# A change to a kernel

A Trainium2 kernel in Tile. Each change is traced through the code before it is run; then its result is given, and at the end why.

## The inputs

From the reference program:

~~~python
D_MODEL = 2048
BATCH = 1
SEQ = 512
DEPTH = 1
N_META = 16
BLOCK = 128
N_PAD = BLOCK - N_META
WINDOW = 128
ATT_HEADS = 16
ATT_KV_HEADS = 4
ATT_GROUP = ATT_HEADS // ATT_KV_HEADS
ATT_HEAD_DIM = D_MODEL // 32
ATT_WIDTH = ATT_HEADS * ATT_HEAD_DIM
ATT_KV_WIDTH = ATT_KV_HEADS * ATT_HEAD_DIM
ML_HEADS = 4
ML_V_DIM = D_MODEL // 8
ML_QK_DIM = ML_V_DIM // 2
ML_WIDTH = ML_HEADS * ML_V_DIM
ML_QK_WIDTH = ML_HEADS * ML_QK_DIM
CONV_WIDTH = 4
GATE_SOFTCAP = 15.0
IN_SIZES = (ATT_WIDTH, ATT_KV_WIDTH, ATT_KV_WIDTH,
            ML_QK_WIDTH, ML_QK_WIDTH, ML_WIDTH,
            ML_WIDTH, ML_HEADS, ML_HEADS)
IN_COLS = sum(IN_SIZES)
MIX_WIDTH = ATT_WIDTH + ML_WIDTH
D_FF = 4 * D_MODEL
N_BUCKETS = 32
MAX_DISTANCE = 128
EPS = 1e-6
NEG = -1e30
kernel_name = "hymba_swa_sink_mlstm_sqrelu"
_drawn_inputs = setup_inputs
def setup_inputs(seed: int = 0) -> dict:
    key = jax.random.key(seed)
    ks = jax.random.split(key, 16)
    f32 = jnp.float32
    nrm = lambda k, shape, s: jax.random.normal(k, shape, f32) * s
    return {
        "x": nrm(ks[0], (BATCH, SEQ, D_MODEL), 1.0),
        "meta_tokens": nrm(ks[1], (N_META, D_MODEL), 1.0),
        "w_in": nrm(ks[2], (DEPTH, D_MODEL, IN_COLS), D_MODEL ** -0.5),
        "conv_w": nrm(ks[3], (DEPTH, CONV_WIDTH, 2 * ML_QK_WIDTH), CONV_WIDTH ** -0.5),
        "conv_b": nrm(ks[4], (DEPTH, 2 * ML_QK_WIDTH), 0.01),
        "b_igate": nrm(ks[5], (DEPTH, ML_HEADS), 0.1),
        "b_fgate": jnp.linspace(3.0, 6.0, ML_HEADS, dtype=f32)[None] + nrm(ks[6], (DEPTH, ML_HEADS), 0.1),
        "attn_sinks": nrm(ks[7], (DEPTH, ATT_HEADS), 0.5),
        "rel_bias": nrm(ks[8], (N_BUCKETS, ATT_HEADS), 0.5),
        "mh_norm": 1.0 + nrm(ks[9], (DEPTH, ML_WIDTH), 0.02),
        "w_out": nrm(ks[10], (DEPTH, MIX_WIDTH, D_MODEL), MIX_WIDTH ** -0.5),
        "norm_mix": 1.0 + nrm(ks[11], (DEPTH, D_MODEL), 0.02),
        "norm_mlp": 1.0 + nrm(ks[12], (DEPTH, D_MODEL), 0.02),
        "w_up": nrm(ks[13], (DEPTH, D_MODEL, D_FF), D_MODEL ** -0.5),
        "w_down": nrm(ks[14], (DEPTH, D_FF, D_MODEL), D_FF ** -0.5),
        "norm_final": 1.0 + nrm(ks[15], (D_MODEL,), 0.02),
    }
def setup_inputs(seed=0):
    import zlib
    import numpy as np
    out = dict(_drawn_inputs(seed))
    spreads = {}
    factors = {'conv_b': 64.0,
     'b_igate': 25.133,
     'attn_sinks': 185.72,
     'mh_norm': 64.652,
     'norm_mix': 4.198,
     'norm_mlp': 10.885,
     'norm_final': 20.753}
    for name, (base, spread) in spreads.items():
        noise = np.random.default_rng([zlib.crc32(name.encode()), seed]).standard_normal(out[name].shape)
        drawn = base * np.exp(spread * noise) if base else spread * noise
        out[name] = __import__('jax').numpy.asarray(drawn.astype(out[name].dtype))
    for name, factor in factors.items():
        out[name] = (out[name] * factor).astype(out[name].dtype)
    return out
~~~

## The kernel

This version passes the check below. Parts that the changes do not touch are left out, as marked.

~~~python
import math
from contextlib import ExitStack
import numpy as np
import concourse.bass as bass
import concourse.tile as tile
from concourse import mybir
from concourse._compat import with_exitstack
F32 = mybir.dt.float32
F32R = mybir.dt.float32r
AF = mybir.ActivationFunctionType
ALU = mybir.AluOpType
PSUM = bass.MemoryType.PSUM
DRAM = bass.MemoryType.DRAM
P = 128
D = 2048
KT = D // P
SEQ = 512
NB = SEQ // P
META = 16
TOK = META + SEQ
HALF = TOK // 2
HEADS = 16
KV = 4
GRP = 4
HD = 64
MH = 4
MV = 256
FF = 8192
NBUCKET = 32
MAXDIST = 128
EPS = 1e-6
NEG = -1e30
NA0 = 4
WARM = 5
NQ = FF // P // 2
HTOK = SEQ // 2
NS_ = 3
MAN = {mybir.EngineType.PE}
ORDER = (0, 1, 3, 4, 6, 5, 2)
VL = 384
VM = 144
Q0, K0, V0, MQ0, MK0, MV0, MO0, G0 = 0, 1024, 1280, 1536, 2048, 2560, 3584, 4608
C_GMIX, C_GMLP, C_MH, C_CW, C_CB, C_SINK, C_GB, C_II = 0, 16, 32, 40, 72, 80, 96, 104
C_ID, C_TRI, C_MASK, C_ONE = 112, 240, 368, 496
C_N = 624
def q_columns():
    cols = []
    for ct in range(8):
        p, g = divmod(ct, GRP)
        for half in range(2):
            h = (2 * p + half) * GRP + g
            cols += list(range(h * HD, (h + 1) * HD))
    return np.array(cols)
def distance_onehot():
    exact = NBUCKET // 2
    d = np.arange(256)
    ratio = np.maximum(d, exact).astype(np.float32) / np.float32(exact)
    large = exact + (
        np.log(ratio) / np.float32(math.log(MAXDIST / exact)) * np.float32(NBUCKET - exact)
    ).astype(np.int32)
    bucket = np.where(d < exact, d, np.minimum(large, NBUCKET - 1))
    oh = np.zeros((P, VL + VM), np.float32)
    for i in range(VL):
        dist = i - 127
        oh[bucket[dist] if 0 <= dist < 128 else NBUCKET, i] = 1.0
    for i in range(VM):
        oh[bucket[i], VL + i] = 1.0
    return oh
@with_exitstack
def hybrid_layer(ctx, tc, io, out):
    nc = tc.nc
    pe, act, dve, pool, sync = nc.tensor, nc.scalar, nc.vector, nc.gpsimd, nc.sync
    cpool = ctx.enter_context(tc.tile_pool(name="cpool", bufs=1))
    wpool = ctx.enter_context(tc.tile_pool(name="wpool", bufs=3))
    xpool = ctx.enter_context(tc.tile_pool(name="xpool", bufs=1))
    gps = ctx.enter_context(tc.tile_pool(name="gps", bufs=4, space=PSUM))
    aps = ctx.enter_context(tc.tile_pool(name="aps", bufs=4, space=PSUM))
    dpool = ctx.enter_context(tc.tile_pool(name="dpool", bufs=1, space=DRAM))
    def bank(shape=(P, 512)):
        return gps.tile(list(shape), F32, tag="g", name="g")
    def abank(shape=(P, 512)):
        return aps.tile(list(shape), F32, tag="a", name="a")
    def xslot(i, shape):
        return xpool.tile(list(shape), F32R, tag=f"s{i}", name=f"s{i}")
    cst = cpool.tile([P, C_N], F32, name="cst")
# ... lines 86 to 93 left out
    mhalf = cpool.tile([P, 8], F32, name="mhalf")
    pool.memset(mhalf[:], -0.5)
    def split(dst_hi, dst_lo, src):
        act.copy(dst_hi, src)
        dve.tensor_tensor(out=dst_lo, in0=src, in1=dst_hi.bitcast(F32), op=ALU.subtract)
    def raw_tile():
        return wpool.tile([P, 2048], F32, tag="raw", name="raw", bufs=2)
    def hi_lo():
        hi = wpool.tile([P, 1024], F32R, tag="whi", name="whi")
        lo = wpool.tile([P, 1024], F32R, tag="wlo", name="wlo")
        return hi, lo
    def units(src):
        raw = raw_tile()
        sync.dma_start(out=raw[:], in_=src)
        for u in range(2):
            hi, lo = hi_lo()
            split(hi[:], lo[:], raw[:, u * 1024 : (u + 1) * 1024])
            yield hi, lo
    def rsqrt_mean(ssq, n, name, width, eps=None):
        v = cpool.tile([P, width], F32, name=name)
        if eps is None:
            pool.tensor_scalar(out=v[:], in0=ssq, scalar1=1.0 / n, scalar2=EPS, op0=ALU.mult, op1=ALU.add)
        else:
            pool.tensor_scalar(out=v[:], in0=ssq, scalar1=1.0 / n, scalar2=None, op0=ALU.mult)
            pool.tensor_tensor(out=v[:], in0=v[:], in1=eps, op=ALU.add)
        pool.tensor_tensor(out=v[:], in0=v[:], in1=mhalf[:, :width], op=ALU.pow)
        return v
    b1 = ExitStack()
    bpool = b1.enter_context(tc.tile_pool(name="bpool", bufs=1))
    qa = [bpool.tile([P, GRP, SEQ], F32, name=f"qa{p}") for p in range(2)]
    mq = bpool.tile([P, MH, SEQ], F32, name="mq")
    mk = bpool.tile([P, MH, TOK], F32, name="mk")
    rbc = bpool.tile([P, TOK], F32, name="rbc")
    xh, xl = [None] * KT, [None] * KT
    wtile = iter(range(64))
    def gemm_wide(bank=bank):
        ps = [bank((P, HALF)) for _ in range(2)]
        for u, (hi, lo) in enumerate(units(io["w1"][next(wtile)])):
# ... lines 132 to 141 left out
    def gemm_real():
        ps = bank()
        for u, (hi, lo) in enumerate(units(io["w1"][next(wtile)])):
            for j in range(8):
                kt = 8 * u + j
                wh, wl = hi[:, j * P : (j + 1) * P], lo[:, j * P : (j + 1) * P]
                xhr, xlr = xh[kt][:, META:], xl[kt][:, META:]
                pe.matmul(ps[:], wh, xhr, start=kt == 0, stop=False)
                pe.matmul(ps[:], wh, xlr, start=False, stop=False)
                pe.matmul(ps[:], wl, xhr, start=False, stop=kt == KT - 1)
        return ps
    groups = [(0, 1), (1, 1)] + [(k, 2) for k in range(2, KT, 2)]
    with tc.tile_pool(name="a0", bufs=1) as a0:
        ps0 = [bank() for _ in range(NA0)]
        warm = a0.tile([P, 256], F32, name="warm", tag="dg")
        dve.memset(warm[:], 0.0)
        act.copy(mhalf[:, :1], mhalf[:, 1:2])
        for _ in range(WARM):
            pe.matmul(ps0[0][:, :256], warm[:, :P], warm[:], start=True, stop=True)
        ssq = cpool.tile([P, NB + 1], F32, name="ssq")
        pool.memset(ssq[:], 1.0)
        def square_sums(b):
            n = P if b < NB else META
            xt = a0.tile([P, D], F32, name="xtok", bufs=2)
            sync.dma_start(out=xt[:n], in_=io["x"][b * P : (b + 1) * P] if b < NB else io["meta"])
            act.activation(xt[:n], xt[:n], AF.Square, accum_out=ssq[:n, b : b + 1])
        for k0, kn in groups:
            xr = a0.tile([P, kn, TOK], F32, name=f"xr{k0}")
# ... lines 170 to 200 left out
        dg = a0.tile([P, NB + 1, P], F32, name="dg", tag="dg")
# ... lines 202 to 210 left out
        rb = a0.tile([P, HEADS], F32, name="rb")
# ... lines 212 to 214 left out
        oh = a0.tile([P, VL + VM], F32, name="oh")
        sync.dma_start(out=oh[:], in_=io["oh"])
        vec = a0.tile([HEADS, VL + VM], F32, name="vec")
# ... lines 218 to 221 left out
        vdram = dpool.tile([HEADS, VL + VM], F32, name="vdram")
        sync.dma_start(out=vdram[:], in_=vec[:])
    def evac_q(ps, ct):
        p, g = divmod(ct, GRP)
        dve.scalar_tensor_tensor(
            out=qa[p][:, g], in0=ps[:], scalar=HD**-0.5, in1=rbc[:, META:], op0=ALU.mult, op1=ALU.mult
        )
    for ct in range(NA0):
        evac_q(ps0[ct], ct)
    def scale_rows(dst, ps):
        for s in range(2):
            sl = slice(s * HALF, (s + 1) * HALF)
            dve.tensor_tensor(out=dst[:, sl], in0=ps[s][:], in1=rbc[:, sl], op=ALU.mult)
    attn = ExitStack()
    apool = attn.enter_context(tc.tile_pool(name="apool", bufs=1, reuse_waits="tile"))
    vtok = apool.tile([P, NB, KV * HD], F32, name="vtok")
    vm = [apool.tile([P, KV * HD], F32, name=f"vm{i}") for i in range(2)]
    kz = {}
    def k_tile(p, ps):
        ks = apool.tile([P, TOK], F32, name="ks", tag="kv_t", bufs=1)
        scale_rows(ks, ps)
        for half in range(2):
            z = apool.tile([P, 832], F32, name=f"kz{p}{half}", tag=f"kz{half}", bufs=2)
# ... lines 245 to 252 left out
    def v_tile(p):
        ps = gemm_wide()
        vs = apool.tile([P, TOK], F32, name="vs", tag="kv_t", bufs=1)
        vx = apool.tile([P, 240], F32, name="vx", tag="pt", bufs=4)
# ... lines 257 to 269 left out
    def load_bias(p):
        b0 = apool.tile([P, 2 * GRP, 144], F32, name="b0")
        bb = apool.tile([P, 2 * GRP, 272], F32, name="bb")
        h0 = 2 * p * GRP
        W = VL + VM
        base = vdram[:]
        def win(off, pstep, n):
            return bass.AP(
                tensor=base.tensor, offset=base.offset + h0 * W + off,
                ap=[[pstep, P], [W, 2 * GRP], [1, n]],
            )
# ... lines 281 to 285 left out
    def attend(p, n):
# ... lines 287 to 290 left out
        for half in range(2):
            kv = 2 * p + half
            pr = apool.tile([P, GRP, width], F32, name="pr", tag="pr", bufs=2)
            st = apool.tile([P, 5, GRP], F32, name="st", tag="st", bufs=4)
# ... lines 295 to 324 left out
        for ci, (c0, v) in enumerate(chunks):
            pts = []
            for half in range(2):
# ... lines 328 to 330 left out
                pt = apool.tile([P, GRP * P], F32, name="pt", tag="pt", bufs=4)
# ... lines 332 to 343 left out
    def conv_tile(c):
        ps = gemm_wide()
        r = bpool.tile([P, TOK + 3], F32, name="cr", tag="cr", bufs=2)
        y = bpool.tile([P, TOK], F32, name="cy", tag="cy", bufs=1)
# ... lines 348 to 369 left out
    NS = NB + 1
    gt = {}
    def gate_tile():
        gr = bpool.tile([P, KT * 8], F32, name="gr")
        gw = bpool.tile([P, KT, 16], F32R, name="gw")
# ... lines 375 to 378 left out
        ps = [bank((P, HALF)) for _ in range(2)]
        for kt in range(KT):
# ... lines 381 to 386 left out
        g16 = bpool.tile([16, TOK], F32, name="g16", tag="cy", bufs=1)
# ... lines 388 to 390 left out
        tp = abank((P, NS, 8))
# ... lines 392 to 395 left out
        G = bpool.tile([P, NS, 8], F32, name="G")
# ... lines 397 to 404 left out
        def small(name):
            return bpool.tile([P, NS, MH], F32, name=name)
        li, lf, t1, t2, z, z2, acc = (small(f"gt{i}") for i in range(7))
# ... lines 408 to 431 left out
        b_, cb, wc, eb = (bpool.tile([P, NS * MH], F32, name=n) for n in ("gb_", "gcb", "gwc", "geb"))
# ... lines 433 to 439 left out
    def open_mlstm(mpool):
        ml["pool"] = mpool
        ml["v"] = mpool.tile([P, NB, MH, MV + 1], F32, name="mv1")
        ml["vm"] = mpool.tile([META, MH, MV + 1], F32, name="mvm")
        ml["C"] = mpool.tile([P, MH, MV + 1], F32, name="C")
        dve.memset(ml["v"][:, :, :, MV:], 1.0)
        dve.memset(ml["vm"][:, :, MV:], 1.0)
    def mv_tile(c):
        h, half = divmod(c, 2)
        ps = gemm_wide()
        vs = ml["pool"].tile([P, TOK], F32, name="mvs", bufs=1)
        scale_rows(vs, ps)
        t = abank((P, NB, P))
        for b in range(NB):
            pe.transpose(t[:, b], vs[:, META + b * P : META + (b + 1) * P], ident)
        act.copy(ml["v"][:, :, h, half * P : (half + 1) * P], t[:])
        t = abank((META, P))
        pe.transpose(t[:], vs[:, :META], ident)
        act.copy(ml["vm"][:, h, half * P : (half + 1) * P], t[:])
    def state_update(s):
# ... lines 460 to 464 left out
        kw = ml["pool"].tile([P, MH, P], F32, name="kw", bufs=1)
        v = ml["vm"] if s == 0 else ml["v"][:, s - 1]
        C = ml["C"]
# ... lines 468 to 480 left out
    def mlstm_block(n):
# ... lines 482 to 485 left out
        db = mp.tile([P, MH, P], F32, name="db", bufs=1)
# ... lines 487 to 493 left out
        e = mp.tile([P, MH, P], F32, name="e", bufs=1)
        qs = mp.tile([P, MH, P], F32, name="qs", bufs=1)
# ... lines 496 to 507 left out
        num = mp.tile([P, MH, MV + 1], F32, name="num", bufs=1)
        st = mp.tile([P, 3, MH], F32, name="mst", bufs=2)
        junk = mp.tile([P, MV], F32, name="mjunk", bufs=1)
# ... lines 511 to 542 left out
    def hm_raw(c):
        h, half = divmod(c, 2)
        return mk[:, h, META:] if half else mq[:, h]
    def mo_evac(c, ps):
        g = ml["pool"].tile([P, SEQ], F32, name=f"mo{c}")
        dve.tensor_tensor(out=g[:], in0=ps[:], in1=rbc[:, META:], op=ALU.mult)
        act.activation(g[:], g[:], AF.Sigmoid)
        return g
# ... lines 551 to 560 left out
    for c in range(8):
        conv_tile(c)
        if c < NB:
            attend(1, c)
    attn.close()
    mls = ExitStack()
    open_mlstm(mls.enter_context(tc.tile_pool(name="mpool", bufs=1, reuse_waits="tile")))
    for c in range(8):
# ... lines 569 to 571 left out
    for c in range(8):
        gates.append(mo_evac(c, gemm_real()))
        if c < NB:
            mlstm_block(c)
    ah, al = [None] * KT, [None] * KT
    for kt in range(KT):
        ah[kt], al[kt] = xslot(2 * kt, (P, SEQ)), xslot(2 * kt + 1, (P, SEQ))
        if kt < 8:
            src = qa[kt // GRP][:, kt % GRP]
        else:
            c = kt - 8
            src = gates[c][:]
            dve.scalar_tensor_tensor(
                out=src, in0=hm_raw(c), scalar=mhn[:, c : c + 1], in1=src, op0=ALU.mult, op1=ALU.mult
            )
        split(ah[kt][:], al[kt][:], src)
    mls.close()
    b1.close()
    NJ = 4
    KQ = KT // 2
    hdram = dpool.tile([NB, P, D], F32, name="hdram")
    fdram = [dpool.tile([P, 4 * HTOK], F32, name=f"fd{i}") for i in range(NQ)]
    ssh = cpool.tile([P, NB, NJ], F32, name="ssh")
    def square_sum(junk, b, j, src):
        act.activation(junk, src, AF.Square, accum_out=ssh[:, b, j : j + 1])
    def tok_gemm(ps, stat, hi, lo, kts, first, last):
        for j, kt in enumerate(kts):
            wh, wl = hi[:, j * 512 : (j + 1) * 512], lo[:, j * 512 : (j + 1) * 512]
            for b in range(NB):
                a, c = stat(kt, b)
                pe.matmul(ps[b][:], a, wh, start=kt == first, stop=False)
                pe.matmul(ps[b][:], a, wl, start=False, stop=False)
                pe.matmul(ps[b][:], c, wh, start=False, stop=kt == last)
    def mix_stat(kt, b):
        t = slice(b * P, (b + 1) * P)
        return ah[kt][:, t], al[kt][:, t]
    b2s = ExitStack()
    b2 = b2s.enter_context(tc.tile_pool(name="b2", bufs=1, reuse_waits="tile"))
    yh, yl = {}, {}
    for j in range(NJ):
        for p in range(7):
            if j < 2:
                yh[p, j] = b2.tile([P, 2, HTOK], F32R, name=f"yh{p}_{j}")
                yl[p, j] = b2.tile([P, 2, HTOK], F32R, name=f"yl{p}_{j}")
    def sum_tile():
        return b2.tile([P, 1024], F32, name="s", tag="s", bufs=NS_)
    NC = 8
    FK = FF // P // NC
    FQ = FK // 2
    fq = {}
    def f_parts(i, src):
        s0 = i % (FQ + 2) * 4
        fq[i] = [[xslot(s0 + 2 * h + n, (P, 2, HTOK)) for n in range(2)] for h in range(2)]
        src = src.rearrange("p (a b c) -> p a b c", a=2, b=2)
        for h, (a, a2) in enumerate(fq[i]):
            split(a[:], a2[:], src[:, h])
    def up_quad(quad):
        raws = []
        for i in range(2):
            if quad % 2:
                raw = b2b.tile([P, 2048], F32, name=f"raw{i}")
            else:
                raw = raw_tile()
            sync.dma_start(out=raw[:], in_=io["w3"][quad, i])
            raws.append(raw)
        x11, x12 = raws[0][:, :1024], raws[0][:, 1024:]
        x22, x21 = raws[1][:, :1024], raws[1][:, 1024:]
        s1, s2, s3, s4 = (sum_tile() for _ in range(4))
        nb = abank if quad % 2 else bank
        pa, pb, pc = (nb((P, 2, HTOK)) for _ in range(3))
        pd = nb((P, HTOK))
        def operand(src):
            w = hi_lo()
            split(w[0][:], w[1][:], src)
            return w
        def product(p, w, out, q0=0, q1=KQ):
            for q in range(q0, q1):
                wh, wl = (t[:, q * P : (q + 1) * P] for t in w)
                ah_, al_ = yh[p, q // 2][:, q % 2], yl[p, q // 2][:, q % 2]
                pe.matmul(out, wh, ah_, start=q == 0, stop=False)
                pe.matmul(out, wh, al_, start=False, stop=False)
                pe.matmul(out, wl, ah_, start=False, stop=q == KQ - 1)
        pp2, pp6 = pa[:, 1], pd[:]
        def w_sum(dst, in0, in1, op):
            dve.tensor_tensor(out=dst[:], in0=in0, in1=in1, op=op)
        if quad == 0:
            pp2, pp6 = pp6, pp2
            w_sum(s1, x21, x22, ALU.add)
            w_sum(s2, s1[:], x11, ALU.subtract)
            w_sum(s4, x12, s2[:], ALU.subtract)
            early = [(p, operand(src), o) for p, src, o in ((0, x11, pa[:, 0]), (1, x12, pp2), (2, s4[:], pc[:, 1]))]
            yield
            product(*early[0], 0, 2)
            yield
            for (p, w, o), q0 in zip(early, (2, 0, 0)):
                product(p, w, o, q0, KQ - 2)
            yield
            for p, w, o in early:
                product(p, w, o, KQ - 2, KQ)
            product(4, operand(s1[:]), pb[:, 1])
            product(3, operand(x22), pc[:, 0])
            w_sum(s3, x11, x21, ALU.subtract)
            product(6, operand(s3[:]), pb[:, 0])
            product(5, operand(s2[:]), pp6)
        else:
            product(0, operand(x11), pa[:, 0])
            product(1, operand(x12), pp2)
            product(3, operand(x22), pc[:, 0])
            w_sum(s1, x21, x22, ALU.add)
            w_sum(s2, s1[:], x11, ALU.subtract)
            product(4, operand(s1[:]), pb[:, 1])
            w_sum(s3, x11, x21, ALU.subtract)
            product(6, operand(s3[:]), pb[:, 0])
            w_sum(s4, x12, s2[:], ALU.subtract)
            product(5, operand(s2[:]), pp6)
            product(2, operand(s4[:]), pc[:, 1])
        if quad == NQ - 1:
            for i in range(0, FQ, 2):
                raw = raw_tile()
                for u in range(2):
                    part = raw[:, u * 1024 : (u + 1) * 1024]
                    sync.dma_start(out=part, in_=fdram[i + u][:])
                    f_parts(i + u, part)
        d = b2b.tile([P, 4, HTOK], F32, name="d", bufs=2)
        sb = b2b.tile([P, HTOK], F32, name="sb")
        u2 = b2b.tile([P, 1, HTOK], F32, name="u2")
        u = b2b.tile([P, 2, HTOK], F32, name="u")
        act.copy(sb[:], pa[:, 0])
        dve.tensor_tensor(out=d[:, 0], in0=sb[:], in1=pp2, op=ALU.add)
        dve.tensor_tensor(out=u2[:, 0], in0=sb[:], in1=pp6, op=ALU.add)
        dve.tensor_tensor(out=u[:], in0=u2[:].to_broadcast([P, 2, HTOK]), in1=pb[:], op=ALU.add)
        dve.tensor_tensor(out=d[:, 3], in0=u[:, 0], in1=pb[:, 1], op=ALU.add)
        dve.tensor_tensor(out=d[:, 1:3], in0=u[:], in1=pc[:], op=ALU.add)
        act.activation(d[:], d[:], AF.Relu)
        act.activation(d[:], d[:], AF.Square)
        act.dma_start(out=fdram[quad][:], in_=d[:].rearrange("p a b -> p (a b)"))
    first_quad = up_quad(0)
    with tc.tile_pool(name="b2a", bufs=1, reuse_waits="tile") as b2a:
        for j in range(NJ):
            cols = slice(j * 512, (j + 1) * 512)
            ps = [bank() for _ in range(NB)]
            hs = []
            for r in range(4):
                for u, (hi, lo) in enumerate(units(io["w2"][j, r])):
                    k0 = 4 * r + 2 * u
                    tok_gemm(ps, mix_stat, hi, lo, (k0, k0 + 1), 0, KT - 1)
                hs.append(b2a.tile([P, 512], F32, name=f"hs{r}", bufs=2))
                sync.dma_start(out=hs[r][:], in_=io["x"][r * P : (r + 1) * P, cols])
                if j > 0:
                    pool.tensor_scalar(
                        out=hs[r][:], in0=hs[r][:], scalar1=sc[:, r : r + 1], scalar2=1.0, op0=ALU.mult, op1=ALU.mult
                    )
            y = b2a.tile([P, 4, SEQ], F32, name="y")
            if j == 0:
                for b in range(NB):
                    dve.tensor_tensor(out=hs[b][:], in0=ps[b][:], in1=hs[b][:], op=ALU.add)
                    square_sum(y[:, 3], b, j, hs[b][:])
                sc = rsqrt_mean(ssh[:, :, 0], 512, "sc", NB)
                for b in range(NB):
                    dve.tensor_scalar(
                        out=hs[b][:], in0=hs[b][:], scalar1=sc[:, b : b + 1], scalar2=None, op0=ALU.mult
                    )
                epss = cpool.tile([P, NB], F32, name="epss")
                pool.tensor_tensor(out=epss[:], in0=sc[:], in1=sc[:], op=ALU.mult)
                pool.tensor_tensor(out=ssh[:, :, 0], in0=ssh[:, :, 0], in1=epss[:], op=ALU.mult)
                pool.tensor_scalar(out=epss[:], in0=epss[:], scalar1=EPS, scalar2=None, op0=ALU.mult)
            else:
                for b in range(NB):
                    dve.scalar_tensor_tensor(
                        out=hs[b][:], in0=ps[b][:], scalar=sc[:, b : b + 1], in1=hs[b][:], op0=ALU.mult, op1=ALU.add
                    )
            for b in range(NB):
                sync.dma_start(out=hdram[b, :, cols], in_=hs[b][:])
            ts = [abank((P, NB, P)) for _ in range(4)]
            def transposes(i, bs):
                for b in bs:
                    pe.transpose(ts[i][:, b], hs[b][:, i * P : (i + 1) * P], ident)
            if j == NJ - 1:
                with tc.manual_schedule(engines=MAN):
                    next(first_quad)
                    for i in range(4):
                        transposes(i, (0, 1))
                    next(first_quad)
                    for i in range(4):
                        transposes(i, (2, 3))
                    next(first_quad)
            else:
                for i in range(4):
                    transposes(i, range(NB))
            for i in range(4):
                kt = 4 * j + i
                src = ts[i][:].rearrange("p a b -> p (a b)")
                act.activation(y[:, i], src, AF.Copy, scale=gmlp[:, kt : kt + 1])
            if j >= 2:
                for i, p in enumerate(ORDER):
                    yh[p, j] = xslot(4 * i + 2 * (j - 2), (P, 2, HTOK))
                    yl[p, j] = xslot(4 * i + 2 * (j - 2) + 1, (P, 2, HTOK))
            y11, y12 = y[:, 0:2, :HTOK], y[:, 0:2, HTOK:]
            y21, y22 = y[:, 2:4, :HTOK], y[:, 2:4, HTOK:]
            t1, t2, t4 = (b2a.tile([P, 2, HTOK], F32, name=f"t{i}")[:] for i in range(3))
            t3 = y12
            split(yh[0, j][:], yl[0, j][:], y11)
            split(yh[1, j][:], yl[1, j][:], y21)
            split(yh[2, j][:], yl[2, j][:], y22)
            dve.tensor_tensor(out=t1, in0=y12, in1=y11, op=ALU.subtract)
            dve.tensor_tensor(out=t2, in0=y22, in1=t1, op=ALU.subtract)
            dve.tensor_tensor(out=t4, in0=y21, in1=t2, op=ALU.subtract)
            dve.tensor_tensor(out=t3, in0=y22, in1=y12, op=ALU.subtract)
            for p, src in ((4, t1), (3, t4), (6, t3), (5, t2)):
                split(yh[p, j][:], yl[p, j][:], src)
            if j > 0:
                for b in range(NB):
                    square_sum(y[:, 3], b, j, hs[b][:])
    ss2 = cpool.tile([P, NB], F32, name="ss2")
    dve.tensor_reduce(out=ss2[:], in_=ssh[:], op=ALU.add, axis=mybir.AxisListType.X)
    rstd2 = rsqrt_mean(ss2[:], D, "rstd2", NB, epss[:])
    r2 = cpool.tile([P, NB], F32, name="r2")
    pool.tensor_tensor(out=r2[:], in0=rstd2[:], in1=rstd2[:], op=ALU.mult)
    pool.tensor_tensor(out=r2[:], in0=r2[:], in1=sc[:], op=ALU.mult)
    with tc.tile_pool(name="b2b", bufs=1, reuse_waits="tile") as b2b:
        for _ in first_quad:
            pass
        for quad in range(1, NQ):
            for _ in up_quad(quad):
                pass
    b2s.close()
    b3 = ctx.enter_context(tc.tile_pool(name="b3", bufs=1, reuse_waits="tile"))
    h1 = [None] * NB
    nf = None
    def add_mlp(ps, b, cols):
        dve.scalar_tensor_tensor(
            out=h1[b][:, cols], in0=ps[:], scalar=r2[:, b : b + 1], in1=h1[b][:, cols],
            op0=ALU.mult, op1=ALU.add,
        )
    for c in range(NC):
        for i in range(c * FQ, (c + 1) * FQ):
            if c > 0:
                fr = b3.tile([P, 4 * HTOK], F32, name="fr", bufs=2)
                sync.dma_start(out=fr[:], in_=fdram[i][:])
                f_parts(i, fr[:])
        def f_stat(kt, b):
            t = slice(b % 2 * P, b % 2 * P + P)
            a, a2 = fq[c * FQ + kt // 2][b // 2]
            return a[:, kt % 2, t], a2[:, kt % 2, t]
        if c == 0:
            for b in range(NB):
                h1[b] = b3.tile([P, D], F32, name=f"h1_{b}")
            nf = b3.tile([P, D], F32, name="nf")
            junk = b3.tile([P, 512], F32, name="junk")
        last = c == NC - 1
        for j in range(NJ):
            if last and j == NJ - 1:
                break
            cols = slice(j * 512, (j + 1) * 512)
            ps = [(abank if j % 2 else bank)() for _ in range(NB)]
            for r in range(2):
                for u, (hi, lo) in enumerate(units(io["w4"][c, j, r])):
                    k0 = 4 * r + 2 * u
                    tok_gemm(ps, f_stat, hi, lo, (k0, k0 + 1), 0, FK - 1)
            for b in range(NB):
                if c == 0:
                    sync.dma_start(out=h1[b][:, cols], in_=hdram[b, :, cols])
                add_mlp(ps[b], b, cols)
                if last:
                    square_sum(junk[:], b, j, h1[b][:, cols])
                    dve.tensor_tensor(out=h1[b][:, cols], in0=h1[b][:, cols], in1=nf[:, cols], op=ALU.mult)
        if c == 1:
            sync.dma_start(out=nf[:], in_=io["nf"])
    cols = slice(3 * 512, D)
    wh, wl = [], []
    for r in range(2):
        raw = raw_tile()
        sync.dma_start(out=raw[:], in_=io["w4"][NC - 1, 3, r])
        for j in range(4):
            kt = 4 * r + j
            wh.append(b3.tile([P, 512], F32R, name=f"lh{kt}"))
            wl.append(b3.tile([P, 512], F32R, name=f"ll{kt}"))
            split(wh[kt][:], wl[kt][:], raw[:, j * 512 : (j + 1) * 512])
    for b in range(NB):
        ps = bank()
        tok = slice(b * P, (b + 1) * P)
        for kt in range(FK):
            a, a2 = f_stat(kt, b)
            pe.matmul(ps[:], a, wh[kt][:], start=kt == 0, stop=False)
            pe.matmul(ps[:], a, wl[kt][:], start=False, stop=False)
            pe.matmul(ps[:], a2, wh[kt][:], start=False, stop=kt == FK - 1)
        add_mlp(ps, b, cols)
        square_sum(junk[:], b, 3, h1[b][:, cols])
        s1 = b3.tile([P, 1], F32, name=f"s1_{b}")
        dve.tensor_reduce(out=s1[:], in_=ssh[:, b], op=ALU.add, axis=mybir.AxisListType.X)
        r = rsqrt_mean(s1[:], D, f"rf{b}", 1, epss[:, b : b + 1])
        cut = 768
        act.activation(h1[b][:, :cut], h1[b][:, :cut], AF.Copy, scale=r[:])
        act.dma_start(out=out[tok, :cut], in_=h1[b][:, :cut])
        dve.tensor_scalar(
            out=h1[b][:, cut:1536], in0=h1[b][:, cut:1536], scalar1=r[:], scalar2=None, op0=ALU.mult
        )
        sync.dma_start(out=out[tok, cut:1536], in_=h1[b][:, cut:1536])
        dve.scalar_tensor_tensor(
            out=h1[b][:, cols], in0=h1[b][:, cols], scalar=r[:], in1=nf[:, cols], op0=ALU.mult, op1=ALU.mult
        )
        sync.dma_start(out=out[tok, cols], in_=h1[b][:, cols])
def layouts(inputs):
    a = {k: np.asarray(v) for k, v in inputs.items()}
    f32 = np.float32
    x = a["x"][0]
    w_in = a["w_in"][0]
    xt = np.concatenate([a["meta_tokens"], x], axis=0).T.reshape(KT, P, TOK).transpose(1, 0, 2)
    cols = q_columns()
    def kslab(w):
        return w.reshape(KT, P, -1).transpose(1, 0, 2)
    wa = kslab(w_in[:, Q0 + cols[: NA0 * P]])
    order = [(K0, 0), (V0, 0), (K0, 1), (V0, 1)]
    tiles = [w_in[:, s + i * P : s + (i + 1) * P] for s, i in order]
    tiles += [w_in[:, Q0 + cols[ct * P : (ct + 1) * P]] for ct in range(NA0, 8)]
    tiles += [w_in[:, MQ0 + i * P : MQ0 + (i + 1) * P] for i in range(8)]
    tiles += [w_in[:, MV0 + i * P : MV0 + (i + 1) * P] for i in range(8)]
    tiles += [w_in[:, MO0 + i * P : MO0 + (i + 1) * P] for i in range(8)]
    w1 = np.stack([kslab(t).reshape(P, 2048) for t in tiles])
    wg = kslab(w_in[:, G0 : G0 + 8]).reshape(P, KT * 8)
    w_out = a["w_out"][0]
    w_out = np.concatenate([w_out[cols], w_out[1024:]], axis=0)
    w2 = w_out.reshape(4, 4, P, 4, 512).transpose(3, 0, 2, 1, 4).reshape(4, 4, P, 2048)
    w3 = a["w_up"][0].reshape(4, 2, 2, P, NQ, 2, P)
    w3 = [[w3[:, kh, :, :, :, i].transpose(3, 2, 0, 1, 4).reshape(NQ, P, 1024) for kh in range(2)] for i in range(2)]
    w3 = np.stack(
        [np.concatenate([w3[0][0], w3[0][1]], axis=2), np.concatenate([w3[1][1], w3[1][0]], axis=2)], axis=1
    )
    w4 = a["w_down"][0].reshape(8, 2, 4, P, 4, 512).transpose(0, 4, 1, 3, 2, 5).reshape(8, 4, 2, P, 2048)
    cst = np.zeros((P, C_N), f32)
    s = np.arange(P)
    cst[:, C_ID : C_ID + P] = np.eye(P, dtype=f32)
    causal = s[:, None] <= s[None, :]
    cst[:, C_TRI : C_TRI + P] = causal
    cst[:, C_MASK : C_MASK + P] = np.where(causal, f32(0.0), f32(NEG))
    cst[:, C_ONE : C_ONE + P] = 1.0
    cst[:16, C_II : C_II + 8] = np.concatenate([np.eye(8, dtype=f32)] * 2)
    cst[:, C_GMIX : C_GMIX + KT] = a["norm_mix"][0].reshape(KT, P).T
    cst[:, C_GMLP : C_GMLP + KT] = a["norm_mlp"][0].reshape(KT, P).T
    cst[:, C_MH : C_MH + 8] = a["mh_norm"][0].reshape(8, P).T
    cst[:, C_CW : C_CW + 32] = a["conv_w"][0].reshape(4, 8, P).transpose(2, 1, 0).reshape(P, 32)
    cst[:, C_CB : C_CB + 8] = a["conv_b"][0].reshape(8, P).T
    cst[:, C_SINK : C_SINK + HEADS] = a["attn_sinks"][0][None]
    cst[:, C_GB : C_GB + 4] = a["b_igate"][0][None]
    cst[:, C_GB + 4 : C_GB + 8] = a["b_fgate"][0][None]
    nf = np.broadcast_to(a["norm_final"][None], (P, D))
    arrays = dict(
        x=x, meta=a["meta_tokens"], xt=xt, wa=wa, w1=w1, wg=wg, w2=w2, w3=w3, w4=w4,
        cst=cst, nf=nf, rel_bias=a["rel_bias"], oh=distance_onehot(),
    )
    return {k: np.ascontiguousarray(v) for k, v in arrays.items()}
def kernel(**inputs):
    import concourse.bacc as _bacc
    from concourse.bass_utils import run_bass_kernel_spmd as _run
    nc = _bacc.Bacc("TRN2", target_bir_lowering=False, num_devices=1)
    arrays, io = {}, {}
    for name, v in layouts(inputs).items():
        arrays[f"in_{name}_dram"] = v
        io[name] = nc.dram_tensor(
            f"in_{name}_dram", v.shape, mybir.dt.from_np(v.dtype), kind="ExternalInput"
        ).ap()
    out = nc.dram_tensor("out_0_dram", (SEQ, D), F32, kind="ExternalOutput").ap()
    with tile.TileContext(nc, schedule_with_timeline_sim=True) as tc:
        hybrid_layer(tc, io, out)
    r = _run(nc, [arrays], core_ids=[0])
    return r.results[0]["out_0_dram"].reshape(1, SEQ, D)
~~~

## The check

Each version is built for the chip and then run in the instruction-level simulator with its race detector on. The run must end, and the outputs must be finite and agree with the reference within bounds. A version can fail by a data race, a semaphore race, a deadlock, NaN or inf, wrong values, a read of memory that it has not written, or a refusal by the build. The simulator fills memory that was never written with NaN and refuses most reads of bytes that still belong to an earlier tile. Tile gives a tile its slot at its first write; tiles of one tag take their slots in the order in which the code first writes them, while other ready work may be reordered; a deadlock over slots is found when the kernel is built.

## Change 1, to the kernel above

~~~diff
--- before.py
+++ after.py
@@ -589,7 +589,7 @@
     b1.close()
     NJ = 4
     KQ = KT // 2
-    hdram = dpool.tile([NB, P, D], F32, name="hdram")
+    hd = [[dpool.tile([P, 512], F32, name=f"hd{j}_{b}") for b in range(NB)] for j in range(NJ)]
     fdram = [dpool.tile([P, 4 * HTOK], F32, name=f"fd{i}") for i in range(NQ)]
     ssh = cpool.tile([P, NB, NJ], F32, name="ssh")
     def square_sum(junk, b, j, src):
@@ -608,23 +608,18 @@
     b2s = ExitStack()
     b2 = b2s.enter_context(tc.tile_pool(name="b2", bufs=1, reuse_waits="tile"))
     yh, yl = {}, {}
-    for j in range(NJ):
-        for p in range(7):
-            if j < 2:
-                yh[p, j] = b2.tile([P, 2, HTOK], F32R, name=f"yh{p}_{j}")
-                yl[p, j] = b2.tile([P, 2, HTOK], F32R, name=f"yl{p}_{j}")
+    for p in ORDER:
+        for j in range(2):
+            yh[p, j] = b2.tile([P, 2, HTOK], F32R, name=f"yh{p}_{j}")
+            yl[p, j] = b2.tile([P, 2, HTOK], F32R, name=f"yl{p}_{j}")
     def sum_tile():
         return b2.tile([P, 1024], F32, name="s", tag="s", bufs=NS_)
-    NC = 8
-    FK = FF // P // NC
-    FQ = FK // 2
-    fq = {}
-    def f_parts(i, src):
-        s0 = i % (FQ + 2) * 4
-        fq[i] = [[xslot(s0 + 2 * h + n, (P, 2, HTOK)) for n in range(2)] for h in range(2)]
-        src = src.rearrange("p (a b c) -> p a b c", a=2, b=2)
-        for h, (a, a2) in enumerate(fq[i]):
-            split(a[:], a2[:], src[:, h])
+    def operand(src):
+        w = hi_lo()
+        split(w[0][:], w[1][:], src)
+        return w
+    def w_sum(dst, in0, in1, op):
+        dve.tensor_tensor(out=dst[:], in0=in0, in1=in1, op=op)
     def up_quad(quad):
         raws = []
         for i in range(2):
@@ -640,10 +635,6 @@
         nb = abank if quad % 2 else bank
         pa, pb, pc = (nb((P, 2, HTOK)) for _ in range(3))
         pd = nb((P, HTOK))
-        def operand(src):
-            w = hi_lo()
-            split(w[0][:], w[1][:], src)
-            return w
         def product(p, w, out, q0=0, q1=KQ):
             for q in range(q0, q1):
                 wh, wl = (t[:, q * P : (q + 1) * P] for t in w)
@@ -652,8 +643,6 @@
                 pe.matmul(out, wh, al_, start=False, stop=False)
                 pe.matmul(out, wl, ah_, start=False, stop=q == KQ - 1)
         pp2, pp6 = pa[:, 1], pd[:]
-        def w_sum(dst, in0, in1, op):
-            dve.tensor_tensor(out=dst[:], in0=in0, in1=in1, op=op)
         if quad == 0:
             pp2, pp6 = pp6, pp2
             w_sum(s1, x21, x22, ALU.add)
@@ -685,13 +674,6 @@
             w_sum(s4, x12, s2[:], ALU.subtract)
             product(5, operand(s2[:]), pp6)
             product(2, operand(s4[:]), pc[:, 1])
-        if quad == NQ - 1:
-            for i in range(0, FQ, 2):
-                raw = raw_tile()
-                for u in range(2):
-                    part = raw[:, u * 1024 : (u + 1) * 1024]
-                    sync.dma_start(out=part, in_=fdram[i + u][:])
-                    f_parts(i + u, part)
         d = b2b.tile([P, 4, HTOK], F32, name="d", bufs=2)
         sb = b2b.tile([P, HTOK], F32, name="sb")
         u2 = b2b.tile([P, 1, HTOK], F32, name="u2")
@@ -741,7 +723,7 @@
                         out=hs[b][:], in0=ps[b][:], scalar=sc[:, b : b + 1], in1=hs[b][:], op0=ALU.mult, op1=ALU.add
                     )
             for b in range(NB):
-                sync.dma_start(out=hdram[b, :, cols], in_=hs[b][:])
+                sync.dma_start(out=hd[j][b][:], in_=hs[b][:])
             ts = [abank((P, NB, P)) for _ in range(4)]
             def transposes(i, bs):
                 for b in bs:
@@ -795,69 +777,191 @@
             for _ in up_quad(quad):
                 pass
     b2s.close()
-    b3 = ctx.enter_context(tc.tile_pool(name="b3", bufs=1, reuse_waits="tile"))
-    h1 = [None] * NB
-    nf = None
-    def add_mlp(ps, b, cols):
+    NC = 8
+    FK = FF // P // NC
+    FQ = FK // 2
+    RING = 24
+    PLAIN = (0, 1, 7, 3)
+    RELEASE = (7, 0, 1, 2, 4, 5, 6, 3)
+    b3s = ExitStack()
+    b3 = b3s.enter_context(tc.tile_pool(name="b3", bufs=1, reuse_waits="tile"))
+    tp = b3
+    banks = iter(range(1 << 20))
+    unit, slots = {}, {}
+    def gbank(shape=(P, 512)):
+        return (bank, abank)[next(banks) // 4 % 2](shape)
+    def ring_unit(key, slot):
+        slots[key] = slot
+        shape = (P, 2, HTOK)
+        if slot < KT:
+            unit[key] = [xslot(2 * slot + n, shape) for n in range(2)]
+        else:
+            unit[key] = [b3.tile(list(shape), F32R, name=f"r{slot}_{n}") for n in range(2)]
+        return unit[key]
+    def form_slots(c, pair):
+        order = PLAIN + (4, 5, 2, 6)
+        if c == 0:
+            free = range(KT, RING) if pair else (14, 15, 0, 1, 2, 3, 4, 5)
+        elif pair == 0:
+            free = [slots[c - 2, 1, f] for f in RELEASE] if c > 1 else range(6, 14)
+        else:
+            free = [slots[c - 1, 0, f] for f in RELEASE]
+        return dict(zip(order, free))
+    frs, fslots = {}, {}
+    def f_load(c, pair):
+        fr = frs[c, pair] = b3.tile([P, 2, 4, HTOK], F32, name="fr", bufs=2)
+        for u in range(2):
+            sync.dma_start(
+                out=fr[:, u].rearrange("p a b -> p (a b)"), in_=fdram[c * FQ + 2 * pair + u][:]
+            )
+        fslots[c, pair] = form_slots(c, pair)
+    def f_unit(c, pair, f, src):
+        hi, lo = ring_unit((c, pair, f), fslots[c, pair][f])
+        split(hi[:], lo[:], src)
+    def f_plain(c, pair):
+        for f, i in zip(PLAIN, range(4)):
+            f_unit(c, pair, f, frs[c, pair][:, :, i])
+    def f_sums(c, pair):
+        a11, a12, a21, a22 = (frs[c, pair][:, :, i] for i in range(4))
+        s1, s2 = (b3.tile([P, 2, HTOK], F32, name=f"fs{i}")[:] for i in range(2))
+        dve.tensor_tensor(out=s1, in0=a21, in1=a22, op=ALU.add)
+        dve.tensor_tensor(out=s2, in0=s1, in1=a11, op=ALU.subtract)
+        dve.tensor_tensor(out=a12, in0=a12, in1=s2, op=ALU.subtract)
+        dve.tensor_tensor(out=a21, in0=a11, in1=a21, op=ALU.subtract)
+        for f, src in ((4, s1), (5, s2), (2, a12), (6, a21)):
+            f_unit(c, pair, f, src)
+    raws_ = iter(range(1 << 20))
+    def raw3(src):
+        raw = raw_tile() if next(raws_) % 3 < 2 else tp.tile([P, 2048], F32, name="raw3")
+        sync.dma_start(out=raw[:], in_=src)
+        return raw
+    def add_block(c, j, d):
+        for b in range(NB):
+            act.activation(d[:, b], d[:, b], AF.Copy, scale=r2[:, b : b + 1])
+            pool.dma_start(out=hd[j][b][:], in_=d[:, b], accum_op=ALU.add)
+    def f_stat(c, kt, b):
+        t = slice(b % 2 * P, b % 2 * P + P)
+        q = kt // 2
+        hi, lo = unit[c, q // 2, ((0, 1), (7, 3))[b // 2][kt % 2]]
+        return hi[:, q % 2, t], lo[:, q % 2, t]
+    def down_classic(c, j, done):
+        def stat(kt, b):
+            return f_stat(c, kt, b)
+        ps = [gbank() for _ in range(NB)]
+        for r in range(2):
+            raw = raw3(io["w4c"][c, j - 2, r])
+            for u in range(2):
+                hi, lo = operand(raw[:, u * 1024 : (u + 1) * 1024])
+                k0 = 4 * r + 2 * u
+                tok_gemm(ps, stat, hi, lo, (k0, k0 + 1), 0, FK - 1)
+        done(c, j, ps)
+    def classic_done(c, j, ps):
+        d = tp.tile([P, NB, 512], F32, name="d", bufs=2)
+        for b in range(NB):
+            act.activation(d[:, b], ps[b][:], AF.Copy, scale=r2[:, b : b + 1])
+            pool.dma_start(out=hd[j][b][:], in_=d[:, b], accum_op=ALU.add)
+    def down_seven(c, j, done):
+        raws = [raw3(io["w4w"][c, j, i]) for i in range(2)]
+        y11, y21 = raws[0][:, :1024], raws[0][:, 1024:]
+        y22, y12 = raws[1][:, :1024], raws[1][:, 1024:]
+        t1, t2, t3, t4 = (tp.tile([P, 1024], F32, name="s", tag="s", bufs=NS_) for _ in range(4))
+        ps = {}
+        def product(p, w):
+            ps[p] = gbank((P, 2, HTOK))
+            wh, wl = w
+            for q in range(FQ):
+                hi, lo = unit[c, q // 2, p]
+                cols = slice(q * HTOK, (q + 1) * HTOK)
+                for t in range(2):
+                    a, a2 = (x[:, q % 2, t * P : (t + 1) * P] for x in (hi, lo))
+                    pe.matmul(ps[p][:, t], a, wh[:, cols], start=q == 0, stop=False)
+                    pe.matmul(ps[p][:, t], a, wl[:, cols], start=False, stop=False)
+                    pe.matmul(ps[p][:, t], a2, wh[:, cols], start=False, stop=q == FQ - 1)
+        product(0, operand(y11))
+        product(1, operand(y21))
+        product(2, operand(y22))
+        w_sum(t1, y12, y11, ALU.subtract)
+        w_sum(t2, y22, t1[:], ALU.subtract)
+        product(4, operand(t1[:]))
+        w_sum(t3, y22, y12, ALU.subtract)
+        product(5, operand(t2[:]))
+        w_sum(t4, y21, t2[:], ALU.subtract)
+        product(6, operand(t3[:]))
+        product(3, operand(t4[:]))
+        d = tp.tile([P, NB, 512], F32, name="d", bufs=2)
+        sb = tp.tile([P, 2, HTOK], F32, name="sb")
+        u0, u1 = (tp.tile([P, 2, HTOK], F32, name=f"u{i}") for i in range(2))
+        act.copy(sb[:], ps[0][:])
+        def c_out(row, col):
+            return d[:, 2 * row : 2 * row + 2, col * HTOK : (col + 1) * HTOK]
+        dve.tensor_tensor(out=c_out(0, 0), in0=sb[:], in1=ps[1][:], op=ALU.add)
+        dve.tensor_tensor(out=u1[:], in0=sb[:], in1=ps[5][:], op=ALU.add)
+        dve.tensor_tensor(out=u0[:], in0=u1[:], in1=ps[6][:], op=ALU.add)
+        dve.tensor_tensor(out=u1[:], in0=u1[:], in1=ps[4][:], op=ALU.add)
+        dve.tensor_tensor(out=c_out(0, 1), in0=u1[:], in1=ps[2][:], op=ALU.add)
+        dve.tensor_tensor(out=c_out(1, 1), in0=u0[:], in1=ps[4][:], op=ALU.add)
+        dve.tensor_tensor(out=c_out(1, 0), in0=u0[:], in1=ps[3][:], op=ALU.add)
+        done(c, j, d)
+    for pair in range(2):
+        f_load(0, pair)
+        f_plain(0, pair)
+    for pair in range(2):
+        f_sums(0, pair)
+    for c in range(NC - 1):
+        down_classic(c, 3, classic_done)
+        f_load(c + 1, 0)
+        f_plain(c + 1, 0)
+        down_seven(c, 0, add_block)
+        f_sums(c + 1, 0)
+        down_seven(c, 1, add_block)
+        f_load(c + 1, 1)
+        down_seven(c, 2, add_block)
+        f_plain(c + 1, 1)
+        f_sums(c + 1, 1)
+    b3s.close()
+    b4 = tp = ctx.enter_context(tc.tile_pool(name="b4", bufs=1, reuse_waits="tile"))
+    c = NC - 1
+    h1 = [b4.tile([P, D], F32, name=f"h1_{b}") for b in range(NB)]
+    for j in range(NJ):
+        for b in range(NB):
+            sync.dma_start(out=h1[b][:, j * 512 : (j + 1) * 512], in_=hd[j][b][:])
+    nf = b4.tile([P, D], F32, name="nf")
+    junk = b4.tile([P, 512], F32, name="junk")
+    sync.dma_start(out=nf[:], in_=io["nf"])
+    def add_mlp(src, b, cols):
         dve.scalar_tensor_tensor(
-            out=h1[b][:, cols], in0=ps[:], scalar=r2[:, b : b + 1], in1=h1[b][:, cols],
-            op0=ALU.mult, op1=ALU.add,
+            out=h1[b][:, cols], in0=src, scalar=r2[:, b : b + 1], in1=h1[b][:, cols], op0=ALU.mult, op1=ALU.add
         )
-    for c in range(NC):
-        for i in range(c * FQ, (c + 1) * FQ):
-            if c > 0:
-                fr = b3.tile([P, 4 * HTOK], F32, name="fr", bufs=2)
-                sync.dma_start(out=fr[:], in_=fdram[i][:])
-                f_parts(i, fr[:])
-        def f_stat(kt, b):
-            t = slice(b % 2 * P, b % 2 * P + P)
-            a, a2 = fq[c * FQ + kt // 2][b // 2]
-            return a[:, kt % 2, t], a2[:, kt % 2, t]
-        if c == 0:
-            for b in range(NB):
-                h1[b] = b3.tile([P, D], F32, name=f"h1_{b}")
-            nf = b3.tile([P, D], F32, name="nf")
-            junk = b3.tile([P, 512], F32, name="junk")
-        last = c == NC - 1
-        for j in range(NJ):
-            if last and j == NJ - 1:
-                break
-            cols = slice(j * 512, (j + 1) * 512)
-            ps = [(abank if j % 2 else bank)() for _ in range(NB)]
-            for r in range(2):
-                for u, (hi, lo) in enumerate(units(io["w4"][c, j, r])):
-                    k0 = 4 * r + 2 * u
-                    tok_gemm(ps, f_stat, hi, lo, (k0, k0 + 1), 0, FK - 1)
-            for b in range(NB):
-                if c == 0:
-                    sync.dma_start(out=h1[b][:, cols], in_=hdram[b, :, cols])
-                add_mlp(ps[b], b, cols)
-                if last:
-                    square_sum(junk[:], b, j, h1[b][:, cols])
-                    dve.tensor_tensor(out=h1[b][:, cols], in0=h1[b][:, cols], in1=nf[:, cols], op=ALU.mult)
-        if c == 1:
-            sync.dma_start(out=nf[:], in_=io["nf"])
+    def last_done(c, j, blk):
+        cols = slice(j * 512, (j + 1) * 512)
+        for b in range(NB):
+            add_mlp(blk[b][:] if j == 2 else blk[:, b], b, cols)
+            square_sum(junk[:], b, j, h1[b][:, cols])
+            dve.tensor_tensor(out=h1[b][:, cols], in0=h1[b][:, cols], in1=nf[:, cols], op=ALU.mult)
+    down_seven(c, 0, last_done)
+    down_seven(c, 1, last_done)
+    down_classic(c, 2, last_done)
     cols = slice(3 * 512, D)
     wh, wl = [], []
     for r in range(2):
         raw = raw_tile()
-        sync.dma_start(out=raw[:], in_=io["w4"][NC - 1, 3, r])
+        sync.dma_start(out=raw[:], in_=io["w4c"][c, 1, r])
         for j in range(4):
             kt = 4 * r + j
-            wh.append(b3.tile([P, 512], F32R, name=f"lh{kt}"))
-            wl.append(b3.tile([P, 512], F32R, name=f"ll{kt}"))
+            wh.append(b4.tile([P, 512], F32R, name=f"lh{kt}"))
+            wl.append(b4.tile([P, 512], F32R, name=f"ll{kt}"))
             split(wh[kt][:], wl[kt][:], raw[:, j * 512 : (j + 1) * 512])
     for b in range(NB):
-        ps = bank()
+        ps = gbank()
         tok = slice(b * P, (b + 1) * P)
         for kt in range(FK):
-            a, a2 = f_stat(kt, b)
+            a, a2 = f_stat(c, kt, b)
             pe.matmul(ps[:], a, wh[kt][:], start=kt == 0, stop=False)
             pe.matmul(ps[:], a, wl[kt][:], start=False, stop=False)
             pe.matmul(ps[:], a2, wh[kt][:], start=False, stop=kt == FK - 1)
-        add_mlp(ps, b, cols)
+        add_mlp(ps[:], b, cols)
         square_sum(junk[:], b, 3, h1[b][:, cols])
-        s1 = b3.tile([P, 1], F32, name=f"s1_{b}")
+        s1 = b4.tile([P, 1], F32, name=f"s1_{b}")
         dve.tensor_reduce(out=s1[:], in_=ssh[:, b], op=ALU.add, axis=mybir.AxisListType.X)
         r = rsqrt_mean(s1[:], D, f"rf{b}", 1, epss[:, b : b + 1])
         cut = 768
@@ -898,6 +1002,13 @@
         [np.concatenate([w3[0][0], w3[0][1]], axis=2), np.concatenate([w3[1][1], w3[1][0]], axis=2)], axis=1
     )
     w4 = a["w_down"][0].reshape(8, 2, 4, P, 4, 512).transpose(0, 4, 1, 3, 2, 5).reshape(8, 4, 2, P, 2048)
+    w4c = w4[:, 2:]
+    w4q = a["w_down"][0].reshape(8, 4, 2, P, 4, 2, 256)[:, :, :, :, :3]
+    w4q = w4q.transpose(0, 4, 2, 5, 3, 1, 6).reshape(8, 3, 2, 2, P, 1024)
+    w4w = np.stack(
+        [np.concatenate([w4q[:, :, 0, 0], w4q[:, :, 1, 0]], axis=3), np.concatenate([w4q[:, :, 1, 1], w4q[:, :, 0, 1]], axis=3)],
+        axis=2,
+    )
     cst = np.zeros((P, C_N), f32)
     s = np.arange(P)
     cst[:, C_ID : C_ID + P] = np.eye(P, dtype=f32)
@@ -916,7 +1027,7 @@
     cst[:, C_GB + 4 : C_GB + 8] = a["b_fgate"][0][None]
     nf = np.broadcast_to(a["norm_final"][None], (P, D))
     arrays = dict(
-        x=x, meta=a["meta_tokens"], xt=xt, wa=wa, w1=w1, wg=wg, w2=w2, w3=w3, w4=w4,
+        x=x, meta=a["meta_tokens"], xt=xt, wa=wa, w1=w1, wg=wg, w2=w2, w3=w3, w4c=w4c, w4w=w4w,
         cst=cst, nf=nf, rel_bias=a["rel_bias"], oh=distance_onehot(),
     )
     return {k: np.ascontiguousarray(v) for k, v in arrays.items()}
~~~

### Trace

1. The hunks in order.
- `hdram` becomes sixteen DRAM tiles `hd[j][b]`, each `[P, 512]`.
- The `yh`/`yl` tiles for j < 2 are created in `ORDER`; `f_parts` goes; `operand` and `w_sum` move outward.
- In `up_quad`, the local helpers and the preload at `quad == NQ - 1` go.
- The mix phase stores to `hd[j][b]`.
- The down projection is rebuilt: a 24-slot ring of operand forms (tags s0..s31 plus `r16_0`..`r23_1`), seven-product blocks for j = 0..2, a classic block for j = 3, accumulating DMAs into `hd`, pool `b3` closed early and a new pool `b4`.
- `layouts` replaces `w4` by `w4c` and `w4w`.

2. `hd`. The store `sync.dma_start(out=hd[j][b][:], in_=hs[b][:])` writes all sixteen tiles before any `accum_op=ALU.add` DMA or the final load into `h1`. The accumulating DMAs are issued from `pool`, the queue that the Trainium skill requires for accumulate. Accumulates of chunks c and c+1 hit the same tile, and the skill warns that such writes are lost without a completion wait. Both are accesses to one tracked tile, so Tile inserts that wait. The changed creation order of `yh`/`yl` moves no index: the keys are unchanged.

3. Ring slots. Is any form overwritten while still needed? Let A = {14, 15, 0..5}, B = {16..23}, C = {6..13}. The map gives c=0: A, B; c=1: C, A; c=2: B, C; c=3: A, B; c=4: C, A; c=5: B, C; c=6: A, B; c=7: C, A. `f_load(c + 1, 1)` only names slots of (c, 0); the writes come in `f_plain(c + 1, 1)`, after `down_seven(c, 2)`. Chunk c+1 pair 0 takes the pair 1 slots of c-1, whose reads ended one trip earlier. After `b3s.close()` only c = 7 is read, and its slots C and A all lie below `KT`, so in `xpool`. No stale read.

4. Forms. `d` in `up_quad` holds (F1,T1), (F2,T1), (F1,T2), (F2,T2). With token halves as rows these are a11, a12, a21, a22. `f_plain` gives form 0 = a11, 1 = a12, 7 = a21, 3 = a22, and `f_stat` picks `((0, 1), (7, 3))[b // 2][kt % 2]`, which agrees. `f_sums` overwrites a12 and a21 in place, after their plain copies and after s1 has read a21. The sums match those of `up_quad`.

5. Layout. `w4q` has axes c, j, f half, column half, P, then q by 256. `w4w[..., 0]` is y11|y21 and `w4w[..., 1]` is y22|y12, as `down_seven` unpacks. `w4c[c, j - 2, r]` has j = 3 at index 1, j = 2 at 0. The output sums are C11 = p0+p1, C12 = p0+p5+p4+p2, C22 = p0+p5+p6+p4, C21 = p0+p5+p6+p3. The algebra closes. Each DVE add has at most one PSUM operand.

6. Tags. In one `down_seven`, t4 takes the slot of t1 in `s` (3 buffers). t1 is last read by `operand(t1[:])`, issued earlier, so no cycle. `fr` has two buffers; `f_load(c + 1, 0)` reuses that of (c, 0), finished by `f_sums(c, 0)`. Seven live banks fit the eight that `gbank` rotates.

7. The accumulation in `product`. `ps[p]` is `(P, 2, HTOK)`: 2 x 256 x 4 = 2048 bytes, one bank. The order is q outer, t inner, with `start=q == 0` for both t. At q=0, t=0, columns 0..255 start and accumulate. At q=0, t=1, `start` is set again. Does it touch columns 0..255? The Trainium skill's PSUM page states that `first_mm` clears the written bits of the whole 2 KiB bank on the quadrants written. Both outputs span 128 partitions, so the bits of t=0 are clear. At q=1, t=0, the first matmul has `start=False`, finds clear bits and overwrites: the q=0 partial is lost. At q=2 and q=3 it accumulates again. For t=1 nothing is lost. So each product's t=0 half (blocks b = 0 and 2) misses a quarter of its terms, finite but wrong. In `up_quad`, by contrast, groups sharing a bank run one after the other, and quad 0 swaps `pp2` and `pp6` so that its interleaved groups sit in different banks. That does not hold here. If the kernel runs on a chip, its values are wrong.

8. Space in `b3`, per partition: ring 16 x 2048 = 32768; `fr` 2 x 8192 = 16384; fs 4096; `raw3` 8192; `s` 3 x 4096 = 12288; `d` 2 x 8192 = 16384; `sb` 2048; `u0`, `u1` 4096. Total 96256. With `wpool` (raw 16384 + whi and wlo 24576 = 40960) and `xpool` (at least 32 x 2048 = 65536) it is 202752, before `cpool`. The limit in the skill's SBUF page is about 208 KiB, 212992. This fits unless left-out lines add some 10 KB.

9. Space in `b4`. `h1` 4 x 8192 = 32768; `nf` 8192; `junk` 2048; `raw3` 8192 (56 calls precede, and 56 % 3 = 2, so it is created here); `s` 12288; `d` 2 x 8192 = 16384; `sb` 2048; `u0`, `u1` 4096; `lh` and `ll` 16 x 2048 = 32768. Total 118784. The three pools come to 118784 + 40960 + 65536 = 225280, without `cpool` (cst alone is 2496). That exceeds 212992 by more than 12000 bytes.

10. Can `b4` be smaller? Every tag has its own name and slots at its own `bufs`, and the pool is open to the end, so the sum stands. `b3` was closed, and it is not counted. The old tail pool had h1 32768 + nf 8192 + junk 2048 + fr 8192 + lh/ll 32768 = 83968, or 190464 with the other two: it fitted. The mix phase of the passing kernel holds `b2` (57344 + 12288) and `b2a` (16384 + 8192 + 6144), 100352 and 206848 in all. That is just under 212992, in keeping with that limit.

11. Ranking. The space excess of `b4` is met when addresses are given, before anything runs. The cleared bits of step 7 would give wrong values on a chip on any schedule if the allocator did find room. The forecast is a build refusal for lack of SBUF, with wrong values as the second possibility.

Verdict before the run: the build refuses it (chance of passing: 3 in 100).

### Result

The version was refused by the build.

~~~text
ValueError: Not enough space for pool "b4" with 116.125 kb per partition, max_allocated=0 in MemoryType.SB. There was 98.96875 kb per partition left
  Pool allocated at kernel.py:922
  line 1046, in kernel: hybrid_layer(tc, io, out)
~~~

## Trying a fix

Step 9 found the space fault: its 118784 bytes plus four padded `s1_` tiles make `b4`'s 116.125 kb, against 98.96875 left. Step 7 found the second, the shared-bank starts. `lh`/`ll` can move into the sixteen ring tiles that the tail's `f_stat` never reads.

~~~diff
--- before.py
+++ after.py
@@ -870,8 +870,8 @@
             ps[p] = gbank((P, 2, HTOK))
             wh, wl = w
-            for q in range(FQ):
-                hi, lo = unit[c, q // 2, p]
-                cols = slice(q * HTOK, (q + 1) * HTOK)
-                for t in range(2):
+            for t in range(2):
+                for q in range(FQ):
+                    hi, lo = unit[c, q // 2, p]
+                    cols = slice(q * HTOK, (q + 1) * HTOK)
                     a, a2 = (x[:, q % 2, t * P : (t + 1) * P] for x in (hi, lo))
                     pe.matmul(ps[p][:, t], a, wh[:, cols], start=q == 0, stop=False)
@@ -943,4 +943,5 @@
     down_classic(c, 2, last_done)
     cols = slice(3 * 512, D)
+    spare = [slots[c, pair, f] for pair in range(2) for f in (4, 5, 2, 6)]
     wh, wl = [], []
     for r in range(2):
@@ -949,6 +950,6 @@
         for j in range(4):
             kt = 4 * r + j
-            wh.append(b4.tile([P, 512], F32R, name=f"lh{kt}"))
-            wl.append(b4.tile([P, 512], F32R, name=f"ll{kt}"))
+            wh.append(xslot(2 * spare[kt], (P, 512)))
+            wl.append(xslot(2 * spare[kt] + 1, (P, 512)))
             split(wh[kt][:], wl[kt][:], raw[:, j * 512 : (j + 1) * 512])
     for b in range(NB):
~~~

Without `lh` and `ll`, `b4` falls by 32768 to 86144 bytes, below the 101344 left; `b3` at 96256 fits too. The eight spare slots of chunk 7 all lie in `xpool`, and their last readers are products of `down_seven(c, 1)`, issued earlier, so no waiting cycle arises. With t outermost each half finishes before the next start clears the bits. The remaining risk is the accumulating DMAs or a slot deadlock that the refusal hid. Chance of passing: 77 in 100.

The patched version passed the check.

The run confirms that the patched version builds and keeps the check's bounds; it was not run on a chip. The patch cures both faults: less space in `b4`, and each half's sum finished before the next start. Neither hunk was tested alone. It gives up no part of the change; `lh` and `ll` now wait for the last products of `down_seven(c, 1)` that read those slots.

## Why change 1 failed

The build reserves each pool's whole size per partition, every tag at its `bufs`; that rule, pool size against space left, comes from the message. Before the change the tail pool took 84096 bytes in all; beside the tiles that `b4` also holds it had only `fr`. The line `b4 = tp = ...` added the scratch of `down_seven` and `raw3` beside `h1` and `lh`/`ll`. The second rule, for the fault that the refusal hid, is the PSUM page's: two accumulation groups open at once in one bank and quadrant cannot both begin with `start`, because the second start clears the first group's bits.

On a chip. The build refuses this version, so no program exists and nothing reaches a chip.

The trace in hindsight. The forecast was right. Step 9 decided it, from the sum over `b4`.

Step 9, "Total 118784": false; the four `s1_{b}` tiles add 128, so 118912. Its "225280" becomes 225408. Step 10, "83968, or 190464": false for the same tiles; 84096 and 190592. Step 1, "seven-product blocks for j = 0..2, a classic block for j = 3": false for the last chunk, where `down_classic(c, 2, last_done)` makes j = 2 classic too.

Step 8 left open whether `b3` fits; the patched version was built with it unchanged, so it does. Its 65536 for `xpool`, given as "at least" and used again in steps 9 and 10, rests on left-out lines; `xh[kt][:, META:]` makes 67584 likely.

Step 7's second fault, the lost q=0 partial in `product`, was not run. It follows from the PSUM page of the Trainium skill, and the patched version does not have it.

To carry over. When a change adds tiles to a pool, sum every tag of that pool at its `bufs`, smallest tiles included, and compare it with what the other pools open at that point leave.
